# A change to a kernel

A Trainium2 kernel in Tile. Each change is traced through the code before it is run; then its result is given, and at the end why.

## The inputs

From the reference program:

~~~python
D_MODEL = 1024
BATCH = 1
SEQ = 512
DEPTH = 2
CHUNK = 64
Q_BLOCK = 128
HEAD_DIM = 128
N_MIX_HEADS = D_MODEL // HEAD_DIM
MIX_WIDTH = N_MIX_HEADS * HEAD_DIM
A_HEADS = N_MIX_HEADS // 2
B_HEADS = N_MIX_HEADS - A_HEADS
C_HEADS = N_MIX_HEADS // 2
D_HEADS = N_MIX_HEADS - C_HEADS
A_HALF = HEAD_DIM // 2
A_W = A_HEADS * HEAD_DIM
B_W = B_HEADS * HEAD_DIM
C_W = C_HEADS * HEAD_DIM
D_W = D_HEADS * HEAD_DIM
CONV_W = 4
ROPE_THETA = 10000.0
RMS_EPS = 1e-6
PLE_DIM = 256
N_GROUPS = 4
EXPERTS_PER_GROUP = 4
N_EXPERTS = N_GROUPS * EXPERTS_PER_GROUP
TOP_K_IN_GROUP = 2
EXPERT_FF = D_MODEL // 2
EVEN_SPLITS = (A_W, A_W, A_W, B_W, B_W, B_W, B_W, B_HEADS, B_HEADS)
ODD_SPLITS = (C_W, C_W, C_W, C_W, C_HEADS, C_HEADS, D_W, D_W, D_W, D_HEADS)
EVEN_IN = sum(EVEN_SPLITS)
ODD_IN = sum(ODD_SPLITS)
kernel_name = 'hybrid_chunk_causal_trunk'
_first_inputs = setup_inputs
_narrow_inputs = setup_inputs
~~~

The reference program's inputs, by name, type and shape:

~~~text
x: float32 [1, 512, 1024]
p: float32 [2, 1, 512, 256]
norm_mix: float32 [2, 1024]
norm_ffn: float32 [2, 1024]
norm_final: float32 [1024]
ab_w_in: float32 [1, 1024, 3592]
ab_w_out: float32 [1, 1024, 1024]
a_lam_q1: float32 [1, 64]
a_lam_k1: float32 [1, 64]
a_lam_q2: float32 [1, 64]
a_lam_k2: float32 [1, 64]
a_subln: float32 [1, 128]
b_conv: float32 [1, 4, 1024]
b_igate_bias: float32 [1, 4]
b_fgate_bias: float32 [1, 4]
b_norm: float32 [1, 128]
cd_w_in: float32 [1, 1024, 3596]
cd_w_out: float32 [1, 1024, 1024]
c_conv: float32 [1, 4, 1536]
c_a_log: float32 [1, 4]
c_dt_bias: float32 [1, 4]
c_norm: float32 [1, 128]
d_fgate_bias: float32 [1, 4]
moe_w_group: float32 [2, 1024, 4]
moe_b_group: float32 [2, 4]
moe_w_router: float32 [2, 1024, 16]
moe_b_router: float32 [2, 16]
moe_w_gate: float32 [2, 16, 1024, 512]
moe_w_up: float32 [2, 16, 1024, 512]
moe_w_down: float32 [2, 16, 512, 1024]
ple_w_gate: float32 [2, 1024, 1024]
ple_w_proj: float32 [2, 256, 1024]
~~~

## The kernel

This version passes the check below. Parts that the changes do not touch are left out, as marked.

~~~python
import math
from contextlib import ExitStack
import concourse.bass as bass
import concourse.tile as tile
from concourse import mybir
from concourse._compat import with_exitstack
F32 = mybir.dt.float32
F32R = mybir.dt.float32r
BF = mybir.dt.bfloat16
I32 = mybir.dt.int32
AF = mybir.ActivationFunctionType
OP = mybir.AluOpType
AX = mybir.AxisListType
S = 512
DM = 1024
T = 4
KD = 8
NH = 4
HD = 128
NE = 16
FF = 512
EPS = 1e-6
NEG = -1e30
NBLK = 23
C_ID, C_IOTA, C_I16, C_E128, C_ONE, C_PIDX, C_GLOB = 0, 128, 256, 272, 288, 289, 296
C_MT, C_CH, C_LT, C_SEL, C_LOAD = 296, 424, 552, 680, 896
C_MN, C_COS, C_SIN, C_EVEN = 1192, 1704, 2216, 1536
C_BAND, C_MP, C_MS, C_ODD, C_END = 2728, 3624, 3752, 1152, 3880
P_SUB, P_BN, P_CN, P_CB, P_CC, P_GE, P_GO, P_RB, P_END = 0, 1, 2, 3, 35, 83, 86, 89, 91
RB = {'v': 4, 'd': 10, 'c0': 12, 'c1': 12, 'c2': 1}
ODD_ORDER = ["C0", "C1", "V", "D0", "C2", "C3", ("C0", "C1"), "D1", ("D0", "C2"), "D2", "D3", ("C3", "D1", "D2", "D3")]
EVEN_OUT = [(0, 1, 2, 3), (4, 5, 6, 7)]
def _head(name):
    return int(name[1]) + (NH if name[0] == "D" else 0)
def _outs(heads):
    return [("out", nh, heads[i], heads[i + 1]) for nh in range(2) for i in range(0, len(heads), 2)]
def _layer_units(layer):
    if layer == 0:
        u = [("T", 2, k) for k in range(4)] + [("gates", 0)]
        for n in range(NH):
            u += [("F", 0, n), ("F", 1, n)]
        u += [("T", 5, k) for k in range(4)] + [("T", 6, k) for k in range(4)]
        for n in range(NH):
            u += [("F", 3, n), ("F", 4, n)]
        for heads in EVEN_OUT:
            u += _outs(heads)
    else:
        u = [("gates", 1)]
        for o in ODD_ORDER:
            if o == "V":
                u += [("T", 8, k) for k in range(4)]
            elif isinstance(o, tuple):
                u += _outs([_head(n) for n in o])
            else:
                u += [("F", i, int(o[1])) for i in ((0, 1, 2, 3) if o[0] == "C" else (6, 7))]
    if len(u) % 2:
        u += [("pad",)]
    u += [("router", layer), ("p", layer), ("pp", 0), ("pp", 1)]
    for e in range(NE + 1):
        u += [(m, e, k) if e < NE else ("pad",) for m in ("gate", "up") for k in range(4)]
        u += [("down", e - 1, k) if e else ("pad",) for k in range(4)]
    for nh in range(2):
        u += [("pg", nh, k) for k in range(4)]
    return u
UNITS = _layer_units(0) + _layer_units(1)
FIRST = [UNITS.index(("router", l)) // 2 + 2 for l in range(2)]
@with_exitstack
def tile_hybrid_trunk(ctx, tc, x, wst, gains, small, lam, cst, out, stop=None):
    nc = tc.nc
    const = ctx.enter_context(tc.tile_pool(name="const", bufs=1))
    st = ctx.enter_context(tc.tile_pool(name="st", bufs=2))
    psm = ctx.enter_context(tc.tile_pool(name="psm", bufs=4, space=bass.MemoryType.PSUM))
    psw = ctx.enter_context(tc.tile_pool(name="psw", bufs=4, space=bass.MemoryType.PSUM))
    dram = ctx.enter_context(tc.tile_pool(name="dram", bufs=1, space=bass.MemoryType.DRAM))
    mm = nc.tensor.matmul
    act = nc.scalar.activation
    stt = nc.vector.scalar_tensor_tensor
    ts = nc.vector.tensor_scalar
    tt = nc.vector.tensor_tensor
    nc.scalar.preload_act_table_set("natural_log_exp_and_others")
    h = const.tile([128, T, DM], F32, name="h")
    for t in range(T):
        nc.sync.dma_start(out=h[:, t, :], in_=x[t * 128:(t + 1) * 128, :])
    sm = const.tile([128, P_END], F32, name="sm")
    nc.gpsimd.dma_start(out=sm, in_=small)
    cs = const.tile([128, C_GLOB], F32, name="cs")
    nc.gpsimd.dma_start(out=cs, in_=cst[:, :C_GLOB])
    ident = cs[:, C_ID:C_ID + 128]
    iota = cs[:, C_IOTA:C_IOTA + 128]
    epsc = const.tile([128, 1], F32, name="epsc")
    nc.vector.memset(epsc, EPS)
    onesm = const.tile([128, 128], F32, name="onesm")
    nc.vector.memset(onesm, 1.0)
    onesb = const.tile([128, 128], BF, name="onesb")
    nc.vector.memset(onesb, 1.0)
    identb = const.tile([128, 128], BF, name="identb")
    nc.vector.tensor_copy(identb, ident)
    maskc = const.tile([128, 128], BF, name="maskc")
    maskq = const.tile([128, 128], BF, name="maskq")
    ltri = const.tile([128, 128], BF, name="ltri")
    sel = const.tile([36, NH, 128], F32R, name="sel")
    with tc.tile_pool(name="cload", bufs=1) as cl:
        c2 = cl.tile([128, C_LOAD], F32, name="c2")
        nc.gpsimd.dma_start(out=c2, in_=cst[:, C_MT:C_MT + C_LOAD])
        nc.vector.tensor_copy(maskq, c2[:, 0:128])
        nc.vector.tensor_copy(maskc, c2[:, 128:256])
        nc.vector.tensor_copy(ltri, c2[:, 256:384])
        nc.vector.tensor_copy(sel, c2[:36, 384:896].rearrange("p (h c) -> p h c", h=NH))
    class W:
        pos = 0
        raw = None
        pools = None
    def weights(cx, raw, split):
        W.pools = (cx.enter_context(tc.tile_pool(name="rawp", bufs=raw)),
                   cx.enter_context(tc.tile_pool(name="wp", bufs=split)))
    def unit(kind, a=None):
        while UNITS[W.pos][0] == "pad":
            W.pos += 1
        assert UNITS[W.pos][0] == kind, (UNITS[W.pos], kind)
        c, half = divmod(W.pos, 2)
        if half == 0 or W.raw is None:
            W.raw = W.pools[0].tile([128, 2, 1024], F32, name="raw")
            nc.sync.dma_start(out=W.raw, in_=wst[c])
        src = W.raw[:, half, :]
        hi = W.pools[1].tile([128, 1024], F32R, name="whi")
        nc.scalar.copy(hi, src)
        lo = W.pools[1].tile([128, 1024], F32R, name="wlo")
        nc.vector.tensor_sub(lo, src, hi.bitcast(F32))
        W.pos += 1
        if a:
            return (hi.rearrange("p (a b) -> p a b", a=a), lo.rearrange("p (a b) -> p a b", a=a))
        return hi, lo
    def mm3(ps, l, r, start, stop):
        mm(ps, l[0], r[0], start=start, stop=False)
        mm(ps, l[0], r[1], start=False, stop=False)
        mm(ps, l[1], r[0], start=False, stop=stop)
    def norm_tile(pool, t, gbc):
        sq = pool.tile([128, DM], F32, name="nsq")
        ss = st.tile([128, 2], F32, name="nss", bufs=4)
        act(sq, h[:, t, :], AF.Square, accum_out=ss[:, 0:1])
        act(ss[:, 1:2], ss[:, 0:1], AF.Ln, bias=epsc, scale=1.0 / DM)
        act(ss[:, 0:1], ss[:, 1:2], AF.Exp, scale=-0.5)
        xn = pool.tile([128, DM], F32, name="xn")
        stt(xn, h[:, t, :], ss[:, 0:1], gbc, op0=OP.mult, op1=OP.mult)
        return xn
    def to_T(src, t, xt):
        for half in range(2):
            ps = psw.tile([128, 4, 128], F32, name="w")
            for d in range(4):
                k = 4 * half + d
                nc.tensor.transpose(ps[:, d, :], src[:, k * 128:(k + 1) * 128], ident)
            o = (slice(None), slice(4 * half, 4 * half + 4), slice(t * 128, (t + 1) * 128))
            nc.scalar.copy(xt[0][o], ps)
            nc.vector.tensor_sub(xt[1][o], ps, xt[0][o].bitcast(F32))
    def gain_bc(pool, i):
        g = pool.tile([128, DM], F32, name="gbc", bufs=1)
        nc.scalar.dma_start(out=g, in_=gains[i:i + 1, :].to_broadcast([128, DM]))
        return g
    def proj_f(xt, w):
        ps = psm.tile([128, S], F32, name="m")
        for k in range(KD):
            mm3(ps, (w[0][:, k, :], w[1][:, k, :]), (xt[0][:, k, :], xt[1][:, k, :]), k == 0, k == KD - 1)
        return ps
    def proj_t(xt, emit):
        w = [unit("T", 2) for _ in range(4)]
        for t in range(T):
            ps = psm.tile([128, 512], F32, name="m")
            c = slice(t * 128, (t + 1) * 128)
            for k in range(KD):
                wk = w[k // 2]
                mm3(ps, (xt[0][:, k, c], xt[1][:, k, c]), (wk[0][:, k % 2, :], wk[1][:, k % 2, :]), k == 0, k == 7)
            emit(t, ps)
    def values(xt, v):
        def emit(t, ps):
            for n in range(NH):
                nc.scalar.copy(v[n][:, t, :HD], ps[:, n * 128:(n + 1) * 128])
        proj_t(xt, emit)
    def conv_silu(tmp, ps, wcol, o, scale=1.0):
        acc = tmp()
        act(acc, ps, AF.Copy, scale=sm[:, wcol + 3:wcol + 4])
        for j in range(1, 4):
            stt(acc[:, j:], ps[:, :S - j], sm[:, wcol + 3 - j:wcol + 4 - j], acc[:, j:], op0=OP.mult, op1=OP.add)
        e = tmp()
        nc.gpsimd.tensor_scalar(e, acc, -80.0, None, op0=OP.max)
        act(e, e, AF.Exp, scale=-1.0)
        act(e, e, AF.Ln, bias=1.0)
        act(e, e, AF.Exp, scale=-1.0)
        stt(o, acc, scale, e, op0=OP.mult, op1=OP.mult)
    def rows_split(r, rows):
        nc.vector.memset(r.bitcast(F32), 0.0)
        nc.scalar.copy(r[0:4, :], rows)
        nc.vector.tensor_sub(r[32:36, :], rows, r[0:4, :].bitcast(F32))
    def bcast(rows, n, which=None):
        ps = psw.tile([128, S], F32, name="w")
        mm(ps, (sel if which is None else which)[:, n, :], rows, start=True, stop=True)
        return ps
    def log_sigmoid_rows(r4, ps, r0, bias):
        f, a = r4(), r4()
        ts(f, ps[r0:r0 + 4, :], bias, None, op0=OP.add)
        ts(a, f, -1.0, None, op0=OP.mult)
        tt(a, a, f, op=OP.max)
        act(a, a, AF.Exp, scale=-1.0)
        act(a, a, AF.Ln, bias=1.0)
        stt(f, f, 0.0, a, op0=OP.min, op1=OP.subtract)
        return f, a
    def cols_of(c, rows):
        ps = psw.tile([128, T, NH], F32, name="w")
        for t in range(T):
            nc.tensor.transpose(ps[:, t, :], rows[:, t * 128:(t + 1) * 128], ident[:4, :4])
        nc.vector.tensor_copy(c, ps)
    def mean_ln(tmp, src, scale):
        sq = tmp()
        act(sq, src, AF.Square)
        ps = psw.tile([128, S], F32, name="w")
        mm(ps, onesm, sq, start=True, stop=True)
        l = tmp()
        act(l, ps, AF.Ln, bias=epsc, scale=scale)
        return l
    def out_proj(mix):
        m = len(mix)
        w = [unit("out", 2) for _ in range(m)]
        for t in range(T):
            c = slice(t * 128, (t + 1) * 128)
            for nh in range(2):
                ps = psm.tile([128, 512], F32, name="m")
                for j in range(m):
                    x_, w_ = mix[j], w[nh * m // 2 + j // 2]
                    mm3(ps, (x_[0][:, c], x_[1][:, c]), (w_[0][:, j % 2, :], w_[1][:, j % 2, :]), j == 0, j == m - 1)
                r = slice(nh * 512, (nh + 1) * 512)
                tt(h[:, t, r], h[:, t, r], ps, op=OP.add)
    def softmax_block(p, ps, n):
        nm = st.tile([128, 4], F32, name="nm", bufs=6)
        nc.vector.reduce_max(nm[:, 0:1], ps[:, :n], axis=AX.X)
        ts(nm[:, 1:2], nm[:, 0:1], -1.0, None, op0=OP.mult)
        act(p[:, :n], ps[:, :n], AF.Exp, bias=nm[:, 1:2], accum_out=nm[:, 2:3])
        nc.vector.reciprocal(nm[:, 3:4], nm[:, 2:3])
        return p, nm[:, 3:4]
    def put_T(wt, p, i):
        ps = psw.tile([128, 4, 128], F32, name="w")
        for j in range(i + 1):
            nc.tensor.transpose(ps[:, j, :], p[:, j * 128:(j + 1) * 128], ident)
        nc.scalar.copy(wt[:, :i + 1, i * 128:(i + 1) * 128], ps[:, :i + 1, :])
    def put_Tj(wt, p, i):
        ps = psw.tile([128, 4, 128], F32, name="w")
        for j in range(i + 1):
            nc.tensor.transpose(ps[:, j, :], p[:, j * 128:(j + 1) * 128], ident)
        for j in range(i + 1):
            nc.scalar.copy(wt[j][:, i * 128:(i + 1) * 128], ps[:, j, :])
    def pv(v, wt):
        o = psw.tile([128, S], F32, name="w")
        for j in range(T):
            w = wt[j] if isinstance(wt, list) else wt[:, j]
            mm(o[:, j * 128:], v[:, j, :HD], w[:, j * 128:], start=(j == 0), stop=(j == T - 1))
        return o
    def norm_T(pool, gi):
        xt = (pool.tile([128, KD, S], F32R, name="xth"), pool.tile([128, KD, S], F32R, name="xtl"))
        with tc.tile_pool(name="np", bufs=2) as np_:
            g = gain_bc(np_, gi)
            for t in range(T):
                to_T(norm_tile(np_, t, g), t, xt)
        return xt
    def finish(pool, src, bufs=7):
        hi = pool.tile([128, S], F32R, name="mixh", bufs=bufs)
        lo = pool.tile([128, S], F32R, name="mixl", bufs=bufs)
        nc.scalar.copy(hi, src)
        nc.vector.tensor_sub(lo, src, hi.bitcast(F32))
        return hi, lo
    def even_mixer():
        with ExitStack() as cx:
            xp = cx.enter_context(tc.tile_pool(name="xp", bufs=1))
            weights(cx, 2, 5)
            xt = norm_T(xp, 0)
            mp = cx.enter_context(tc.tile_pool(name="mp", bufs=2))
            tmp = lambda: mp.tile([128, S], F32, name="tmp", bufs=8)
            ce = mp.tile([128, C_EVEN], F32, name="ce", bufs=1)
# ... lines 276 to 279 left out
            acol = mp.tile([128, T, NH], F32, name="acol", bufs=1)
            ecol = mp.tile([128, T, NH], F32, name="ecol", bufs=1)
            mrs = mp.tile([36, S], F32R, name="mrs", bufs=1)
            lmb = st.tile([128, 4], F32, name="lmb", bufs=1)
            sgain = st.tile([128, 1], F32, name="sgain", bufs=1)
            nlam = lmb[:, 2:3]
            lm = mp.tile([128, 4, 64], F32, name="lm", bufs=1)
            nc.gpsimd.dma_start(out=lm, in_=lam[None].to_broadcast([128, 4, 64]))
            lmt = mp.tile([128, 2, 64], F32, name="lmt", bufs=1)
# ... lines 289 to 295 left out
            va = [mp.tile([128, T, HD + 1], F32, name="v", bufs=6) for _ in range(NH)]
# ... lines 297 to 314 left out
            for n in range(NH):
                qk = mp.tile([128, 2, S], F32, name="qk")
# ... lines 317 to 319 left out
                sw = mp.tile([128, 2, S], F32, name="sw", bufs=1)
# ... lines 321 to 325 left out
                wt = mp.tile([128, 4, S], F32, name="wt", bufs=1)
                for i in range(T):
                    nk = 128 * (i + 1)
                    pr = []
                    for m in range(2):
                        ps = psw.tile([128, S], F32, name="w")
# ... lines 332 to 335 left out
                    c1 = st.tile([128, 1], F32, name="c1", bufs=4)
                    tt(c1, pr[1][1], nlam, op=OP.mult)
                    ts(pr[1][0][:, :nk], pr[1][0][:, :nk], c1, None, op0=OP.mult)
                    stt(pr[0][0][:, :nk], pr[0][0][:, :nk], pr[0][1], pr[1][0][:, :nk], op0=OP.mult, op1=OP.add)
                    put_T(wt, pr[0][0], i)
# ... lines 341 to 345 left out
            vb = [mp.tile([128, T, HD + 1], F32, name="v", bufs=6) for _ in range(NH)]
# ... lines 347 to 349 left out
            og = mp.tile([128, T, 512], F32, name="og", bufs=1)
# ... lines 351 to 355 left out
            for n in range(NH):
                qk = mp.tile([128, 2, S], F32, name="qk")
# ... lines 358 to 363 left out
                at = mp.tile([128, 4, S], F32, name="wt", bufs=1)
                for j in range(T):
# ... lines 366 to 368 left out
                    ps = psw.tile([128, S], F32, name="w")
                    mm(ps[:, c], k[:, j * 128:(j + 1) * 128], q[:, c], start=True, stop=True)
                    tt(at[:, j, c], at[:, j, c], ps[:, c], op=OP.mult)
                nd = [psw.tile([128, 2, HD + 1], F32, name="w") for _ in range(2)]
# ... lines 373 to 376 left out
                dn = st.tile([128, 2, T], F32, name="dn")
# ... lines 378 to 388 left out
                act(dn[:, 1, :], dn[:, 1, :], AF.Ln, bias=epsc, scale=1.0 / HD)
                act(dn[:, 1, :], dn[:, 1, :], AF.Exp, scale=-0.5)
                for t in range(T):
                    stt(o3[:, t, :], o3[:, t, :], dn[:, 1, t:t + 1], og[:, t, n * 128:(n + 1) * 128],
                        op0=OP.mult, op1=OP.mult)
                ps = psw.tile([128, T, 128], F32, name="w")
                for t in range(T):
                    nc.tensor.transpose(ps[:, t, :], o3[:, t, :], ident)
                ps = ps.rearrange("p t d -> p (t d)")
                hi = mp.tile([128, S], F32R, name="mixh", bufs=7)
                lo = mp.tile([128, S], F32R, name="mixl", bufs=7)
                bn = sm[:, P_BN:P_BN + 1]
                act(hi, ps, AF.Copy, scale=bn)
                stt(lo, ps, bn, hi.bitcast(F32), op0=OP.mult, op1=OP.subtract)
                mixb.append((hi, lo))
            out_proj(mixb)
    def odd_mixer():
        with ExitStack() as cx:
            xp = cx.enter_context(tc.tile_pool(name="xp", bufs=1))
            weights(cx, 2, 4)
            xt = norm_T(xp, 2)
            mp = cx.enter_context(tc.tile_pool(name="mp", bufs=2))
            ring = ["c0"]
            tmp = lambda: mp.tile([128, S], F32, name=ring[0], bufs=RB[ring[0]])
            co = mp.tile([128, C_ODD], F32, name="co", bufs=1)
            nc.gpsimd.dma_start(out=co, in_=cst[:, C_BAND:C_BAND + C_ODD])
            band = lambda i: co[:, 128 * i:128 * i + 128][:, None, :].to_broadcast([128, T, 128])
            mpos = co[:, C_MP - C_BAND:C_MP - C_BAND + 128]
            mstr = co[:, C_MS - C_BAND:C_MS - C_BAND + 128]
            idb = ident[:, None, :].to_broadcast([128, T, 128])
            q3 = lambda a: a.rearrange("p (c i) -> p c i", c=T)
            blk = lambda a, c: a[:, c * 128:(c + 1) * 128]
            bcol = mp.tile([128, T, NH], F32, name="bcol", bufs=1)
            betc = mp.tile([128, T, NH], F32, name="betc", bufs=1)
            ktc = mp.tile([128, T, NH], F32, name="ktc", bufs=1)
            brs = mp.tile([36, S], F32R, name="brs", bufs=1)
            crs = mp.tile([36, S], F32R, name="crs", bufs=1)
            gps = proj_f(xt, unit("gates", 8))
            r4 = lambda: tmp()[0:4, :]
            one4 = cs[0:4, C_ONE:C_ONE + 1].to_broadcast([4, S])
            ea = st.tile([4, 1], F32, name="ea", bufs=1)
            act(ea, sm[0:4, P_GO + 1:P_GO + 2], AF.Exp)
            sp, sa = r4(), r4()
            ts(sp, gps[0:4, :], sm[0:4, P_GO:P_GO + 1], None, op0=OP.add)
            ts(sa, sp, -1.0, None, op0=OP.mult)
            tt(sa, sa, sp, op=OP.max)
            act(sa, sa, AF.Exp, scale=-1.0)
            act(sa, sa, AF.Ln, bias=1.0)
            stt(sp, sp, 0.0, sa, op0=OP.max, op1=OP.add)
            ts(sp, sp, ea, -1.0, op0=OP.mult, op1=OP.mult)
            for c in range(T):
                nc.vector.tensor_tensor_scan(blk(sa, c), blk(one4, c), blk(sp, c), 0.0, op0=OP.mult, op1=OP.add)
            cols_of(bcol, sa)
            rows_split(brs, sa)
            be = r4()
            ts(be, gps[32:36, :], -80.0, None, op0=OP.max)
            act(be, be, AF.Exp, scale=-1.0)
            act(be, be, AF.Ln, bias=1.0)
            act(be, be, AF.Exp, scale=-1.0)
            cols_of(betc, be)
            act(ktc, bcol, AF.Exp)
            tt(ktc, ktc, betc, op=OP.mult)
            lf, fc = log_sigmoid_rows(r4, gps, 64, sm[64:68, P_GO:P_GO + 1])
            nc.vector.tensor_tensor_scan(fc, one4, lf, 0.0, op0=OP.mult, op1=OP.subtract)
            rows_split(crs, fc)
            mix = {}
            def mixer_c(o_, n):
                q, k, v = tmp(), tmp(), tmp()
                conv_silu(tmp, proj_f(xt, unit("F", 8)), P_CC + 4 * n, q)
                conv_silu(tmp, proj_f(xt, unit("F", 8)), P_CC + 4 * (NH + n), k)
                conv_silu(tmp, proj_f(xt, unit("F", 8)), P_CC + 4 * (2 * NH + n), v)
                gc = tmp()
                nc.scalar.copy(gc, proj_f(xt, unit("F", 8)))
                for src, sc in ((q, HD ** -0.5), (k, 1.0)):
                    l = mean_ln(tmp, src, 1.0)
                    act(l, l, AF.Exp, scale=-0.5)
                    stt(src, src, sc, l, op0=OP.mult, op1=OP.mult)
                bb = bcast(brs, n)
                dc = st.tile([128, 2, T], F32, name="dc")
                nc.vector.tensor_copy(dc[:, 0, :], bb[:, 127::128])
                tt(dc[:, 1, :], dc[:, 0, :], bcol[:, :, n], op=OP.subtract)
                act(dc, dc, AF.Exp)
                gn, gt, qd = tmp(), tmp(), tmp()
                for c in range(T):
                    stt(blk(gn, c), blk(bb, c), bcol[:, c, n:n + 1], mstr, op0=OP.subtract, op1=OP.max)
                    stt(blk(gt, c), blk(bb, c), bcol[:, c, n:n + 1], mpos, op0=OP.subtract, op1=OP.min)
                act(qd, bb, AF.Exp)
                act(gn, gn, AF.Exp, scale=-1.0)
                act(gt, gt, AF.Exp)
                tt(qd, qd, q, op=OP.mult)
                col = lambda a: a[:, :, None].to_broadcast([128, T, 128])
                ps = psw.tile([128, T, 128], F32, name="w")
                for c in range(T):
                    nc.tensor.transpose(ps[:, c, :], blk(k, c), ident)
                kt = tmp()
                nc.scalar.copy(q3(kt), ps)
                ps = psw.tile([128, T, 128], F32, name="w")
                for c in range(T):
                    nc.tensor.transpose(ps[:, c, :], blk(v, c), ident)
                vt = tmp()
                nc.scalar.copy(q3(vt), ps)
                ps = psw.tile([128, T, 128], F32, name="w")
                for c in range(T):
                    mm(ps[:, c, :], blk(k, c), blk(k, c), start=True, stop=True)
                for c in range(T):
                    stt(blk(gn, c), ps[:, c, :], betc[:, c, n:n + 1], blk(gn, c), op0=OP.mult, op1=OP.mult)
                ps = psw.tile([128, T, 128], F32, name="w")
                for c in range(T):
                    mm(ps[:, c, :], blk(k, c), blk(q, c), start=True, stop=True)
                tt(q3(gt), q3(gt), ps, op=OP.mult)
                ps = psw.tile([128, T, 128], F32, name="w")
                for c in range(T):
                    nc.tensor.transpose(ps[:, c, :], blk(gn, c), ident)
                at, ti, tv, xs = tmp(), tmp(), tmp(), tmp()
                nc.scalar.copy(q3(at), ps)
                tt(q3(ti), q3(gn), band(0), op=OP.mult)
                tt(q3(ti), q3(ti), idb, op=OP.add)
                ps = psw.tile([128, T, 128], F32, name="w")
                for c in range(T):
                    nc.tensor.transpose(ps[:, c, :], blk(ti, c), ident)
                nc.scalar.copy(q3(tv), ps)
                for i in range(1, 7):
                    ps = psw.tile([128, T, 128], F32, name="w")
                    for c in range(T):
                        mm(ps[:, c, :], blk(at, c), blk(ti, c), start=True, stop=True)
                    tt(q3(xs), ps, band(i), op=OP.mult)
                    if i < 6:
                        ps = psw.tile([128, T, 128], F32, name="w")
                        for c in range(T):
                            mm(ps[:, c, :], blk(tv, c), blk(xs, c), start=True, stop=True)
                        tt(q3(ti), q3(ti), ps, op=OP.add)
                    ps = psw.tile([128, T, 128], F32, name="w")
                    for c in range(T):
                        mm(ps[:, c, :], blk(xs, c), blk(tv, c), start=True, stop=True)
                    tt(q3(tv), q3(tv), ps, op=OP.add)
                u, w, tb = tmp(), tmp(), tmp()
                tt(q3(tb), q3(tv), col(betc[:, :, n]), op=OP.mult)
                ps = psw.tile([128, T, 128], F32, name="w")
                for c in range(T):
                    mm(ps[:, c, :], blk(tb, c), blk(vt, c), start=True, stop=True)
                nc.scalar.copy(q3(u), ps)
                tt(q3(tv), q3(tv), col(ktc[:, :, n]), op=OP.mult)
                ps = psw.tile([128, T, 128], F32, name="w")
                for c in range(T):
                    mm(ps[:, c, :], blk(kt, c), blk(tv, c), start=True, stop=True)
                nc.scalar.copy(q3(w), ps)
                kd = tmp()
                tt(q3(kd), q3(kt), col(dc[:, 1, :]), op=OP.mult)
                o = psw.tile([128, T, 128], F32, name="w")
                sn = None
                for c in range(T):
                    if c:
                        ps = psw.tile([128, 128], F32, name="w")
                        mm(ps, blk(w, c), sn, start=True, stop=True)
                        tt(blk(u, c), blk(u, c), ps, op=OP.subtract)
                        mm(o[:, c, :], sn, blk(qd, c), start=True, stop=False)
                    mm(o[:, c, :], blk(u, c), blk(gt, c), start=(c == 0), stop=True)
                    if c < T - 1:
                        ps = psw.tile([128, 128], F32, name="w")
                        mm(ps, blk(kd, c), blk(u, c), start=True, stop=True)
                        s2 = mp.tile([128, 128], F32, name="state")
                        if c:
                            stt(s2, sn, dc[:, 0, c:c + 1], ps, op0=OP.mult, op1=OP.add)
                        else:
                            nc.vector.tensor_copy(s2, ps)
                        sn = s2
                oo = o.rearrange("p c i -> p (c i)")
                l = mean_ln(tmp, oo, 1.0 / HD)
                e = tmp()
                nc.gpsimd.tensor_scalar(e, gc, -80.0, None, op0=OP.max)
                act(e, e, AF.Exp, scale=-1.0)
                act(e, e, AF.Ln, bias=1.0)
                stt(e, l, 0.5, e, op0=OP.mult, op1=OP.add)
                act(e, e, AF.Exp, scale=-1.0)
                stt(e, oo, sm[:, P_CN:P_CN + 1], e, op0=OP.mult, op1=OP.mult)
                tt(e, e, gc, op=OP.mult)
                mix[o_] = finish(mp, e, 5)
            def mixer_d(o_, n, vd):
                q, k = tmp(), tmp()
                act(q, proj_f(xt, unit("F", 8)), AF.Copy, scale=HD ** -0.5)
                nc.scalar.copy(k, proj_f(xt, unit("F", 8)))
                wt = [tmp() for _ in range(T)]
                for i in range(T):
                    nk = 128 * (i + 1)
                    ps = psw.tile([128, S], F32, name="w")
                    mm(ps[:, :nk], q[:, i * 128:nk], k[:, :nk], start=True, stop=False)
                    mm(ps[:, :nk], sel[:, n, :], crs[:, :nk], start=False, stop=False)
                    mm(ps[:, nk - 128:nk], identb, maskq, start=False, stop=True)
                    p, r = softmax_block(tmp(), ps, nk)
                    ts(p[:, :nk], p[:, :nk], r, None, op0=OP.mult)
                    put_Tj(wt, p, i)
                o = pv(vd[n], wt)
                mix[o_] = finish(mp, o, 5)
            vd = []
            for o in ODD_ORDER:
                ring[0] = {"V": "v", "C0": "c0", "C1": "c1", "C2": "c0", "C3": "c1"}.get(o, "d")
                if o == "V":
                    vd = [q3(tmp()) for _ in range(NH)]
                    values(xt, vd)
                elif isinstance(o, tuple):
                    out_proj([mix.pop(n) for n in o])
                elif o[0] == "C":
                    mixer_c(o, int(o[1]))
                else:
                    mixer_d(o, int(o[1]), vd)
    yrow = dram.tile([NBLK * 128, DM], F32, name="yrow")
    xrow = dram.tile([S, DM], F32, name="xrow")
    def moe(cx, layer):
        kp_ = cx.enter_context(tc.tile_pool(name="kp", bufs=1))
        cw = kp_.tile([128, 2, T], F32, name="cw")
        rowf = kp_.tile([128, 2, T], F32, name="rowf")
        rowi = kp_.tile([128, 2, T], I32, name="rowi")
        exi = kp_.tile([1, 8], I32, name="exi")
        exf = kp_.tile([1, 8], F32, name="exf")
        tokf = kp_.tile([128, NBLK], F32, name="tokf")
        toki = kp_.tile([128, NBLK], I32, name="toki")
        pj = kp_.tile([128, T, DM], F32, name="pj")
        weights(cx, 5, 8)
        with tc.tile_pool(name="ro", bufs=1) as rp:
            xt = (rp.tile([128, KD, S], F32R, name="xth"), rp.tile([128, KD, S], F32R, name="xtl"))
            with tc.tile_pool(name="np", bufs=2) as np_:
                g = gain_bc(np_, 2 * layer + 1)
                for t in range(T):
                    xn = norm_tile(np_, t, g)
                    to_T(xn, t, xt)
                    nc.gpsimd.dma_start(out=xrow[t * 128:(t + 1) * 128, :], in_=xn)
            wr = unit("router", 8)
            ps = psm.tile([128, S], F32, name="m")
            for half in range(2):
                c = slice(half * 256, (half + 1) * 256)
                for k in range(KD):
                    mm3(ps[:, c], (wr[0][:, k, :], wr[1][:, k, :]), (xt[0][:, k, c], xt[1][:, k, c]), k == 0, k == KD - 1)
            rl = rp.tile([20, S], F32, name="rl")
            ts(rl, ps[:20, :], sm[:20, P_RB + layer:P_RB + layer + 1], None, op0=OP.add)
            lp = psw.tile([128, T, 20], F32, name="w")
            for t in range(T):
                nc.tensor.transpose(lp[:, t, :], rl[:, t * 128:(t + 1) * 128], ident[:20, :20])
            lg = rp.tile([128, T, 20], F32, name="lg")
            nc.vector.tensor_copy(lg, lp)
            i16 = cs[:, C_I16:C_I16 + 16][:, None, :].to_broadcast([128, T, 16])
            i4 = cs[:, C_I16:C_I16 + 4][:, None, :].to_broadcast([128, T, 4])
            def first_max(v, w, ii, name):
                m = rp.tile([128, T], F32, name=name + "m")
                nc.vector.reduce_max(m, v, axis=AX.X)
                b = lambda a: a[:, :, None].to_broadcast([128, T, w])
                o = rp.tile([128, T, w], F32, name=name + "o")
                tt(o, v, b(m), op=OP.is_equal)
                tt(o, o, ii, op=OP.mult)
                f = rp.tile([128, T], F32, name=name + "f")
                nc.vector.tensor_reduce(f, o, axis=AX.X, op=OP.min)
                tt(o, ii, b(f), op=OP.is_equal)
                return m, o
            gm, go = first_max(lg[:, :, 0:4], 4, i4, "g")
            b4 = lambda a: a[:, :, None].to_broadcast([128, T, 4])
            pen = rp.tile([128, T, 4], F32, name="pen")
            ts(pen, go, -NEG, NEG, op0=OP.mult, op1=OP.add)
            ev = rp.tile([128, T, NE], F32, name="ev")
            for gq in range(4):
                tt(ev[:, :, 4 * gq:4 * gq + 4], lg[:, :, 4 + 4 * gq:8 + 4 * gq], b4(pen[:, :, gq]), op=OP.add)
            m1, o1 = first_max(ev, NE, i16, "a")
            ev2 = rp.tile([128, T, NE], F32, name="ev2")
            stt(ev2, o1, 3 * NEG, ev, op0=OP.mult, op1=OP.add)
            m2, o2 = first_max(ev2, NE, i16, "b")
            ob = rp.tile([128, T, NE], BF, name="ob")
            tt(ob, o1, o2, op=OP.add)
            pp = psw.tile([128, T + 1, NE], F32, name="w")
            for t in range(T):
                for j in range(t):
                    mm(pp[:, t, :], onesb, ob[:, j, :], start=(j == 0), stop=False)
                mm(pp[:, t, :], ltri, ob[:, t, :], start=(t == 0), stop=True)
            for j in range(T):
                mm(pp[:, T, :], onesb, ob[:, j, :], start=(j == 0), stop=(j == T - 1))
            pos = rp.tile([128, T + 1, NE], F32, name="pos")
            nc.vector.tensor_copy(pos, pp)
            ext = rp.tile([128, 2, NE], F32, name="ext")
            cnt = pos[:, T, :]
            ts(ext[:, 0, :], cnt, 128.0, None, op0=OP.is_gt)
            stt(ext[:, 0, :], cnt, 256.0, ext[:, 0, :], op0=OP.is_gt, op1=OP.add)
            stt(ext[:, 0, :], cnt, 384.0, ext[:, 0, :], op0=OP.is_gt, op1=OP.add)
            nc.vector.tensor_tensor_scan(ext[:, 1, :], cs[:, C_ONE:C_ONE + 1].to_broadcast([128, NE]),
                                         ext[:, 0, :], 0.0, op0=OP.mult, op1=OP.add)
            e128 = cs[:, C_E128:C_E128 + NE]
            rb = rp.tile([128, NE], F32, name="rb")
            tt(rb, ext[:, 1, :], ext[:, 0, :], op=OP.subtract)
            ts(rb, rb, 128.0, 15.0 * 128.0, op0=OP.mult, op1=OP.add)
            tt(rb, rb, e128, op=OP.subtract)
            b16 = lambda a: a[:, None, :].to_broadcast([128, T, NE])
            rw = rp.tile([128, 2, T, NE], F32, name="rw")
            p4 = pos[:, :T, :]
            ts(rw[:, 1], p4, 128.0, None, op0=OP.is_ge)
            tt(rw[:, 0], rw[:, 1], b16(rb), op=OP.mult)
            tt(rw[:, 0], rw[:, 0], p4, op=OP.add)
            tt(rw[:, 0], rw[:, 0], b16(e128), op=OP.add)
            stt(rw[:, 1], p4, 256.0, rw[:, 1], op0=OP.is_ge, op1=OP.add)
            stt(rw[:, 1], p4, 384.0, rw[:, 1], op0=OP.is_ge, op1=OP.add)
            stt(rw[:, 1], rw[:, 1], -128.0, p4, op0=OP.mult, op1=OP.add)
            slot = rp.tile([128, 2, T], F32, name="slot")
            blkn = rp.tile([128, 2, T], F32, name="blkn")
            om = rp.tile([128, 2, T, NE], F32, name="om")
            for j, o in enumerate((o1, o2)):
                tt(om[:, 0], o, rw[:, 0], op=OP.mult)
                nc.vector.reduce_sum(rowf[:, j, :], om[:, 0], axis=AX.X)
                tt(om[:, 1], o, rw[:, 1], op=OP.mult)
                nc.vector.reduce_sum(slot[:, j, :], om[:, 1], axis=AX.X)
            nc.vector.tensor_copy(rowi, rowf)
            tt(blkn, rowf, slot, op=OP.subtract)
            ts(blkn, blkn, 1.0 / 128.0, None, op0=OP.mult)
            wh = rp.tile([128, 2 * T, 128], BF, name="wh")
            wb = rp.tile([128, 2 * T, 2, NBLK], BF, name="wb")
            eqb = rp.tile([128, 2 * T, NBLK], F32, name="eqb")
            tt(eqb, cs[:, C_IOTA:C_IOTA + NBLK][:, None, :].to_broadcast([128, 2 * T, NBLK]),
               blkn.rearrange("p a b -> p (a b)")[:, :, None].to_broadcast([128, 2 * T, NBLK]), op=OP.is_equal)
            ts(wb[:, :, 0, :], eqb, cs[:, C_PIDX:C_PIDX + 1], None, op0=OP.mult)
            tp = psw.tile([128, NBLK], F32, name="w")
            for i in range(2 * T):
                j, t = divmod(i, T)
                ts(wb[:, i, 1, :], eqb[:, i, :], 128.0 * t, None, op0=OP.mult)
                ts(wh[:, i, :], iota, slot[:, j, t:t + 1], None, op0=OP.is_equal)
                for m in range(2):
                    mm(tp, wh[:, i, :], wb[:, i, m, :], start=(i + m == 0), stop=(i + m == 2 * T))
            nc.vector.tensor_copy(toki, tp)
            nc.vector.tensor_copy(tokf, tp)
            pt = rp.tile([128, T, 4], F32, name="pt")
            tt(pt, lg[:, :, 0:4], b4(gm), op=OP.subtract)
            act(pt, pt, AF.Exp)
            ptop = rp.tile([128, T], F32, name="ptop")
            nc.vector.reduce_sum(ptop, pt, axis=AX.X)
            nc.vector.reciprocal(ptop, ptop)
            ee = rp.tile([128, T], F32, name="ee")
            tt(ee, m2, m1, op=OP.subtract)
            act(ee, ee, AF.Exp)
            er = rp.tile([128, T], F32, name="er")
            ts(er, ee, 1.0, None, op0=OP.add)
            nc.vector.reciprocal(er, er)
            tt(cw[:, 0, :], er, ptop, op=OP.mult)
            tt(cw[:, 1, :], cw[:, 0, :], ee, op=OP.mult)
            xe = rp.tile([1, 8, NE], F32, name="xe")
            tt(xe, cs[0:1, C_IOTA:C_IOTA + 8][:, :, None].to_broadcast([1, 8, NE]),
               ext[0:1, 1:2, :].to_broadcast([1, 8, NE]), op=OP.is_ge)
            nc.vector.reduce_sum(exf, xe, axis=AX.X)
            nc.vector.tensor_copy(exf[:, 7:8], ext[0:1, 1, NE - 1:NE])
            nc.vector.tensor_copy(exi, exf)
            pw = unit("p", 2)
            w = [unit("pp", 2) for _ in range(2)]
            for t in range(T):
                c = slice(t * 128, (t + 1) * 128)
                for nh in range(2):
                    ps = psm.tile([128, 512], F32, name="m")
                    for j in range(2):
                        mm3(ps, (pw[0][:, j, c], pw[1][:, j, c]), (w[nh][0][:, j, :], w[nh][1][:, j, :]), j == 0, j == 1)
                    nc.scalar.copy(pj[:, t, nh * 512:(nh + 1) * 512], ps)
        with tc.tile_pool(name="wk", bufs=2) as wk:
            def gather(idx):
                xg = wk.tile([128, DM], F32, name="xg", bufs=3)
                nc.gpsimd.indirect_dma_start(out=xg, out_offset=None, in_=xrow,
                                             in_offset=bass.IndirectOffsetOnAxis(ap=idx, axis=0))
                return xg
            def turned(xg, emit):
                for half in range(2):
                    ps = psw.tile([128, 4, 128], F32, name="w")
                    for d in range(4):
                        k = 4 * half + d
                        nc.tensor.transpose(ps[:, d, :], xg[:, k * 128:(k + 1) * 128], ident)
                    emit(slice(4 * half, 4 * half + 4), ps)
            def split_x(xg):
                eh = wk.tile([128, KD, 128], F32R, name="eh")
                el = wk.tile([128, KD, 128], F32R, name="el")
                def emit(k, ps):
                    nc.scalar.copy(eh[:, k, :], ps)
                    nc.vector.tensor_sub(el[:, k, :], ps, eh[:, k, :].bitcast(F32))
                turned(xg, emit)
                return eh, el
            def swiglu(g, u):
                s = wk.tile([128, FF], F32, name="sg")
                ts(s, g, -80.0, None, op0=OP.max)
                act(s, s, AF.Exp, scale=-1.0)
                act(s, s, AF.Ln, bias=1.0)
                act(s, s, AF.Exp, scale=-1.0)
                tt(s, s, g, op=OP.mult)
                tt(s, s, u, op=OP.mult)
                ps = psw.tile([128, 4, 128], F32, name="w")
                for f in range(4):
                    nc.tensor.transpose(ps[:, f, :], s[:, f * 128:(f + 1) * 128], ident)
                return ps
            xg = [gather(toki[:, e:e + 1]) for e in range(2)]
            xs = [split_x(xg[0])]
            hs = None
            for e in range(NE + 1):
                if e < NE:
                    if e + 2 < NE:
                        xg.append(gather(toki[:, e + 2:e + 3]))
# ... lines 780 to 782 left out
                    for m in ("gate", "up"):
                        ps = psm.tile([128, FF], F32, name="m")
# ... lines 785 to 791 left out
                    hh = wk.tile([128, 4, 128], F32R, name="hh")
                    hl = wk.tile([128, 4, 128], F32R, name="hl")
# ... lines 794 to 796 left out
                if e:
                    yp = [psm.tile([128, 512], F32, name="m") for _ in range(2)]
# ... lines 799 to 803 left out
                    y = wk.tile([128, DM], F32, name="y", bufs=3)
# ... lines 805 to 809 left out
            cnt = st.tile([128, 1], F32, name="cnt", bufs=1)
            nc.vector.memset(cnt, 0.0)
            with tc.For_i(0, nx, 1) as xi:
                eq = wk.tile([128, NBLK], F32, name="eq", bufs=1)
                ef = wk.tile([128, 1], F32, name="ef", bufs=1)
                ei = wk.tile([1, 1], I32, name="ei", bufs=1)
                ti = wk.tile([128, 1], I32, name="ti", bufs=1)
# ... lines 817 to 824 left out
                for c in (0, 1, 2, 3, 10, 11):
                    r = W.pools[0].tile([128, 2, 1024], F32, name="raw")
                    nc.sync.dma_start(out=r, in_=wst[bass.ds(ex * 6 + (FIRST[layer] + c), 1)].rearrange("o p a b -> (o p) a b"))
                    wraw.append(r)
                xt_ = wk.tile([128, KD, 128], F32, name="xgt", bufs=1)
                turned(gather(ti), lambda k, ps: nc.vector.tensor_copy(xt_[:, k, :], ps))
                gu = []
                for m in range(2):
                    ps = psm.tile([128, FF], F32, name="m")
# ... lines 834 to 838 left out
                ht = wk.tile([128, 4, 128], F32, name="sg")
                nc.vector.tensor_copy(ht, ps)
                y = wk.tile([128, DM], F32, name="y", bufs=3)
                for nh in range(2):
                    ps = psm.tile([128, 512], F32, name="m")
# ... lines 844 to 850 left out
    def ple(cx, cw, rowi, pj):
        mp = cx.enter_context(tc.tile_pool(name="pl", bufs=1))
        xt = (mp.tile([128, KD, S], F32R, name="xth"), mp.tile([128, KD, S], F32R, name="xtl"))
        for t in range(T):
            for j in range(2):
                yg = mp.tile([128, DM], F32, name="yg", bufs=4)
# ... lines 857 to 861 left out
        for nh in range(2):
            w = [unit("pg", 2) for _ in range(4)]
            for t in range(T):
                ps = psm.tile([128, 512], F32, name="m")
# ... lines 866 to 869 left out
                s = mp.tile([128, 512], F32, name="sg", bufs=3)
# ... lines 871 to 877 left out
    def finish_h():
        for t in range(T):
            nc.sync.dma_start(out=out[t * 128:(t + 1) * 128, :], in_=h[:, t, :])
    for layer in range(2):
        (odd_mixer if layer else even_mixer)()
        if layer == 0:
            with tc.tile_pool(name="zp", bufs=1) as zp:
                zt = zp.tile([128, DM], F32, name="zt")
# ... lines 886 to 895 left out
    with tc.tile_pool(name="np", bufs=2) as np_:
# ... lines 897 to 994 left out
_NAMES = ["x", "wst", "gains", "small", "lam", "cst"]
def kernel(**inputs):
# ... lines 997 to 1004 left out
    for name in _NAMES:
        a = _np.ascontiguousarray(packed[name])
        arrays[f"in_{name}_dram"] = a
        args.append(nc.dram_tensor(f"in_{name}_dram", a.shape, _mybir.dt.from_np(a.dtype), kind="ExternalInput").ap())
    args.append(nc.dram_tensor("out_0_dram", (S, DM), F32, kind="ExternalOutput").ap())
# ... lines 1010 to 1014 left out
~~~

## The check

Each version is built for the chip and then run in the instruction-level simulator with its race detector on. The run must end, and the outputs must be finite and agree with the reference within bounds. A version can fail by a data race, a semaphore race, a deadlock, NaN or inf, wrong values, a read of memory that it has not written, or a refusal by the build. The simulator fills memory that was never written with NaN and refuses most reads of bytes that still belong to an earlier tile. Tile gives a tile its slot at its first write; tiles of one tag take their slots in the order in which the code first writes them, while other ready work may be reordered; a deadlock over slots is found when the kernel is built.

## Change 1, to the kernel above

~~~diff
--- before.py
+++ after.py
@@ -27,7 +27,7 @@
 C_MN, C_COS, C_SIN, C_EVEN = 1192, 1704, 2216, 1536
 C_BAND, C_MP, C_MS, C_ODD, C_END = 2728, 3624, 3752, 1152, 3880
 P_SUB, P_BN, P_CN, P_CB, P_CC, P_GE, P_GO, P_RB, P_END = 0, 1, 2, 3, 35, 83, 86, 89, 91
-RB = {'v': 4, 'd': 10, 'c0': 12, 'c1': 12, 'c2': 1}
+RB = {'v': 4, 'd': 10, 'c0': 8, 'c1': 8, 'c2': 8}
 ODD_ORDER = ["C0", "C1", "V", "D0", "C2", "C3", ("C0", "C1"), "D1", ("D0", "C2"), "D2", "D3", ("C3", "D1", "D2", "D3")]
 EVEN_OUT = [(0, 1, 2, 3), (4, 5, 6, 7)]
 def _head(name):
@@ -581,7 +581,7 @@
                 mix[o_] = finish(mp, o, 5)
             vd = []
             for o in ODD_ORDER:
-                ring[0] = {"V": "v", "C0": "c0", "C1": "c1", "C2": "c0", "C3": "c1"}.get(o, "d")
+                ring[0] = {"V": "v", "C0": "c0", "C1": "c1", "C2": "c2", "C3": "c0"}.get(o, "d")
                 if o == "V":
                     vd = [q3(tmp()) for _ in range(NH)]
                     values(xt, vd)
~~~

### Trace

1. Diff, by hunk.
   - Hunk 1 alters `RB`: tags `c0` and `c1` go from 12 slots to 8, and `c2` from 1 to 8. These are the `mp` tiles `[128, S]` F32 that `tmp` hands out in `odd_mixer`.
   - Hunk 2 alters the tag map: C2 uses tag `c2` instead of `c0`, and C3 uses `c0` instead of `c1`. No semaphore, bank, shape or index changes.

2. Space. In the old map no head selects `c2`, so the tags held 12 + 12 = 24 slots. Now they hold 8 + 8 + 8 = 24. One slot is 512 × 4 = 2048 bytes per partition, so the total is unchanged at 48 KiB. Tags `v` and `d` keep 4 and 10. No growth.

3. Name lookup. `tmp` evaluates `RB[ring[0]]` with `c0`, `c1`, `c2`, `v` or `d`; each is a key. The rows before the loop (`sp`, `sa`, `be`, `f`, `a`) use `ring = ["c0"]`. They are at most five tiles, last read by `rows_split(crs, fc)` and earlier lines, so none is needed by C0's body. This closes.

4. Does one head of `mixer_c` fit in 8 slots? A tile takes its slot at its first write and keeps it until its last accessor. First writes for C0, in order: acc, e, q; acc, e, k; acc, e, v; gc. During v's convolution the live tiles are q, k, acc, e, v, which is 5. After `gc` the live set is q, k, v, gc: 4. Each `mean_ln` adds sq and l, for 6.

5. The middle of the head. `gn`, `gt` and `qd` bring the set to q, k, v, gc, gn, gt, qd: 7. `nc.scalar.copy(q3(kt), ps)` makes it 8, exactly full. Can `vt` then get a slot? The last reader of v is `nc.tensor.transpose(ps[:, c, :], blk(v, c), ident)`, which precedes the first write of `vt` and does not depend on it. So v's slot comes free and the count is again 8: q, k, gc, gn, gt, qd, kt, vt.

6. Next, `mm(ps[:, c, :], blk(k, c), blk(q, c), ...)` is the last read of q and k, leaving gc, gn, gt, qd, kt, vt: 6. `at` makes 7. `tt(q3(ti), q3(gn), band(0), op=OP.mult)` makes 8, and is the last read of gn, whose transposes came before. Then `tv` takes gn's slot: gc, gt, qd, kt, vt, at, ti, tv. Full at 8.

7. Loop trip i = 1: `tt(q3(xs), ps, band(i), op=OP.mult)` is the first write of `xs`, a ninth tile. Can any of the eight be released before it?
   - gc: read by `nc.gpsimd.tensor_scalar(e, gc, ...)` and `tt(e, e, gc, ...)` at the head's end.
   - gt and qd: read in the recurrence by `mm(o[:, c, :], blk(u, c), blk(gt, c), ...)` and `blk(qd, c)`.
   - kt: read by the matmul that makes `w`, and for `kd`.
   - vt: read by `mm(ps[:, c, :], blk(tb, c), blk(vt, c), ...)`.
   - at and ti: read by `mm(ps[:, c, :], blk(at, c), blk(ti, c), ...)` up to i = 6.
   - tv: read by `blk(xs, c), blk(tv, c)` in this same trip, then used for `tb`.

8. Could reordering free one? The later reads of ti, tv and at depend on `xs` through `tt(q3(ti), q3(ti), ps, op=OP.add)` and `tt(q3(tv), q3(tv), ps, op=OP.add)`. The kt and vt matmuls need the final tv. gt, qd and gc are read after `u` and `w`, which come from that tv. Every release lies behind the write of `xs`, which waits for a release: a cycle. Trips 2 to 6 reuse the same `xs`, so they are never reached.

9. Remaining places. After the loop, `tb` and `u` would need gc, gt, qd, kt, vt, tv, tb, u: 8, which fits. Nine is thus the peak; 12 slots held it. C1, C2 and C3 each run the same body on 8 slots and meet the same ninth tile. `mixer_d` on tag `d` is untouched. The mix results sit in `mixh` and `mixl` with their own 5 slots, so moving C2 and C3 to other tags touches no result.

10. Weighing. The only fault found is the ninth live tile at `xs` in C0. It holds on every schedule, since the dependence is through data, and a slot deadlock is found when the kernel is built, before any value is computed. Space is unchanged, so no earlier refusal is expected. The forecast is a deadlock over slots of tag `c0`.

Verdict before the run: it deadlocks (chance of passing: 3 in 100).

### Result

The version deadlocked.

~~~text
DeadlockException: Deadlock detected!
Tile c0_6505 (needed by I-6520, InstTensorTensor from kernel.py::514) is waiting for a slot of tag 'c0' (without tag= or offset=, a tile's tag is its name) of pool 'mp' (bufs=8); all of that tag's slots are held by c0_6398, c0_6454, c0_6455, c0_6473, c0_6480, c0_6502, c0_6503, c0_6504.
Tile raw_8523 (needed by I-8524, InstDMACopy from kernel.py::123) is waiting for a slot of tag 'raw' (without tag= or offset=, a tile's tag is its name) of pool 'rawp' (bufs=2); all of that tag's slots are held by raw_8304, raw_8421.
Tile whi_8417 (needed by I-8418, InstTensorCopy from kernel.py::126) is waiting for a slot of tag 'whi' (without tag= or offset=, a tile's tag is its name) of pool 'wp' (bufs=4); all of that tag's slots are held by whi_8198, whi_8204, whi_8274, whi_8306.
If the tiles on a line above must be live at the same time, raise bufs= for their tag or give some of them another tag.
  line 1010, in kernel: with _tile.TileContext(nc) as tc:
~~~

## Trying a fix

Step 7 found it: `c0_6505`, waiting at `kernel.py::514`, is `xs`, the ninth live tile against `bufs=8`; the eight named holders are that step's list. A repair must house `xs` elsewhere. Tag `d` has ten slots, and `mixer_d` needs seven, so the split of 8, 8, 8 stays.

~~~diff
--- before.py
+++ after.py
@@ -500,5 +500,6 @@
                 for c in range(T):
                     nc.tensor.transpose(ps[:, c, :], blk(gn, c), ident)
-                at, ti, tv, xs = tmp(), tmp(), tmp(), tmp()
+                at, ti, tv = tmp(), tmp(), tmp()
+                xs = mp.tile([128, S], F32, name="d", bufs=RB["d"])
                 nc.scalar.copy(q3(at), ps)
                 tt(q3(ti), q3(gn), band(0), op=OP.mult)
~~~

With `xs` on `d`, each C head peaks at eight: gc, gt, qd, kt, vt, at, ti, tv; later `tb` and `u` again reach eight. One D head needs q, k, four `wt` and one `p`, seven of ten, and earlier heads release their tiles without needing later ones. No slot is added, so space is unchanged. The `raw` and `whi` waits should clear with the first. The remaining risk is a second slot wait on `d`, which program order argues against. Chance of passing: 92 in 100.

The patched version passed the check.

The run confirms that eight slots hold a C head once `xs` sits on `d`; it was not run on a chip. The patch cures the fault, but gives up separate rings: `d` now serves C and D heads. "`mixer_d` needs seven" is false: the most is five, as at the `p` of `i = 2`, beside q, k, `wt[0]` and `wt[1]`. q and k are last read before the last `p` is written, and each `p` is last read by the transposes before its `wt` copies. "`tb` and `u` again reach eight" is false: seven is the most there. "A repair must house `xs` elsewhere" is too strong: the message also names raising `bufs=`.

## Why change 1 failed

A tile holds its slot until its last access, so a tag needs a slot for each tile already written whose last access must wait for another's first write, and one for that other tile. The rule comes from the message and the code. Before the change, twelve slots on each of `c0` and `c1` covered the nine that a C head needs.

On a chip. The build stops while the instructions are being ordered, so no program exists and nothing reaches a chip.

The trace in hindsight. Steps 7 and 8 decided it. Step 4 counts high at "for 6": `l` is first written after the matmul that reads sq last, so five is the most there. Step 9 counts high at "vt, tv, tb, u: 8, which fits": `u` is first written by the copy after the matmul that reads vt and tb last, so gc, gt, qd, kt, tv and u are six there. After the loop the most is seven, at `tb` and again at `kd`. Neither overcount changes the verdict: both fit, and nine is the peak, as step 9 says. The patched version's pass shows that eight slots per tag suffice for C0 to C3 without `xs`, and that ten `d` slots hold `xs` beside the D heads.

To carry over. When a change lowers `bufs` for a tag, or puts more tiles on it, count at each first write the tiles of that tag already written whose last access depends on that write, directly or through other waits; the tag needs at least the largest count, the new tile included. A tile whose last access merely comes later in the code, and can run before that write, need not be counted.
